# A change to a kernel

A Trainium2 kernel in raw Bass. Each change is traced through the code before it is run; then its result is given, and at the end why.

## The inputs

From the reference program:

~~~python
D_MODEL = 1024
BATCH = 1
SEQ = 256
DEPTH = 2
GRID_W = 64
D_MIX = D_MODEL
GROUP_W = D_MIX // 4
HEAD_DIM = 64
CONV_A_WIDTH = 31
GQA_HEADS = GROUP_W // HEAD_DIM
GQA_KV_HEADS = 2
CHUNK = 128
SGU_GROUPS = GROUP_W // HEAD_DIM
SGU_GROUP_DIM = GROUP_W // SGU_GROUPS
MLA_HEADS = GROUP_W // HEAD_DIM
MLA_Q_LORA = 3 * D_MODEL // 16
MLA_KV_LORA = D_MODEL // 8
MLA_NOPE = 64
MLA_ROPE = 32
MLA_V = GROUP_W // MLA_HEADS
Q_BLOCK = 128
ROPE_THETA = 10000.0
D_FF = 2816
FFN_CONV_WIDTH = 3
DEEPNORM_ALPHA = (2 * DEPTH) ** 0.25
DEEPNORM_BETA = (8 * DEPTH) ** -0.25
LN_EPS = 1e-5
RMS_EPS = 1e-6
SPLIT_SIZES = (2 * GROUP_W,
               GQA_HEADS * HEAD_DIM,
               GQA_KV_HEADS * HEAD_DIM,
               GQA_KV_HEADS * HEAD_DIM,
               2 * GROUP_W,
               MLA_Q_LORA,
               MLA_KV_LORA,
               MLA_ROPE)
D_IN_PROJ = sum(SPLIT_SIZES)
FFN_RESIDUAL = 0.5
SSD_HEADS = 16
SSD_HEAD_DIM = 64
SSD_GROUPS = 2
BLOCK = 128
def setup_inputs(seed=0):
    out = dict(first_inputs(seed))
    for name, value in second_inputs(seed + 1).items():
        if name != "x":
            out[name + "_2"] = value
    return out
def setup_inputs(seed=0):
    import zlib
    import numpy as np
    out = dict(_drawn_inputs(seed))
    spreads = {}
    factors = {'conv_a_b': 6.826,
     'ln_a_g': 8.0,
     'ln_a_b': 8.0,
     'qk_norm_q': 8.0,
     'qk_norm_k': 8.0,
     'sgu_ln_g': 8.0,
     'sgu_ln_b': 8.0,
     'sgu_b': 8.0,
     'mla_q_norm': 8.0,
     'mla_kv_norm': 8.0,
     'ffn_conv_b': 5.047,
     'mem_norm_2': 7.318,
     'mem_knorm_2': 8.0,
     'ssd_conv_b_2': 3.876,
     'attn_bqkv_2': 4.558,
     'attn_qnorm_2': 7.924,
     'attn_knorm_2': 8.0,
     'attn_sinks_2': 117.503,
     'attn_bo_2': 4.145,
     'xattn_norm_2': 8.0,
     'xattn_qnorm_2': 8.0}
    for name, (base, spread) in spreads.items():
        noise = np.random.default_rng([zlib.crc32(name.encode()), seed]).standard_normal(out[name].shape)
        drawn = base * np.exp(spread * noise) if base else spread * noise
        out[name] = __import__('jax').numpy.asarray(drawn.astype(out[name].dtype))
    for name, factor in factors.items():
        out[name] = (out[name] * factor).astype(out[name].dtype)
    return out
~~~

## The kernel

This version passes the check below. Parts that the changes do not touch are left out, as marked.

~~~python
from contextlib import ExitStack
import numpy as np
import concourse.bass as bass
from concourse import mybir
ALU = mybir.AluOpType
ACT = mybir.ActivationFunctionType
F32 = mybir.dt.float32
F32R = mybir.dt.float32r
AX_X = mybir.AxisListType.X
P = 128
T = 256
TT = T // P
D = 1024
KT = D // P
HALF = 512
# ... lines 16 to 18 left out
UNIT = 2048
RING = 3
# ... lines 21 to 31 left out
MASKED = -1e30
def constant_columns():
# ... lines 34 to 40 stand in the diff
        out[name] = (at, w)
        at += w
    return out, at
def constants():
    cols, total = constant_columns()
    c = np.zeros((P, total), np.float32)
    def put(name, a):
        at, w = cols[name]
        a = np.asarray(a, np.float32)
        c[:a.shape[0], at:at + w] = a
    def rope(head_dim, t):
# ... lines 52 to 56 left out
        cos = np.zeros((head_dim, len(t)), np.float32)
        sin = np.zeros((head_dim, len(t)), np.float32)
        rot = np.zeros((head_dim, head_dim), np.float32)
# ... lines 60 to 69 left out
    eye = np.eye(P)
# ... lines 71 to 75 left out
    cos, sin, rot = rope(64, t)
    put("rope_cos", np.tile(cos, (2, 1)))
    put("rope_sin", np.tile(sin, (2, 1)))
    rot2 = np.kron(np.eye(2), rot)
    put("rot_q", rot2.T)
    for v in range(2):
        dup = np.zeros((P, P))
        for b in range(2):
            dup[64 * b:64 * b + 64, 64 * v:64 * v + 64] = np.eye(64)
# ... lines 85 to 96 stand in the diff
    k = np.arange(2 * P)[None, :]
    dist = i + P - k
    ok = (dist >= 0) & (dist < P)
    band = np.where(ok, dist, -MASKED)
    put("band", np.concatenate([band[:, P:], band], axis=1))
    put("pool_count", np.tile(np.concatenate(
        [np.float32(1) / np.minimum(t[:POOL_PAD] + 1, w).astype(np.float32) for w in POOL_WINDOWS])[None], (P, 1)))
    put("slopes", np.tile(np.repeat([-2.0 ** (-8.0 * (h + 1) / 16) for h in range(16)], TT)[None], (P, 1)))
# ... lines 105 to 122 left out
        at = 0
# ... lines 124 to 128 left out
RAW_UNITS = {"mla0": "m0.mv", "mla1": "m1.mv", "pool": "spo3"}
IN_ORDER = (0, 1, 2, 3, 6, 7, 4, 5)
OUT_ORDER = (1, 2, 3, 0)
# ... lines 132 to 134 left out
SSD_OUT_ORDER = (4, 5, 6, 7, 0, 1, 2, 3)
# ... lines 136 to 138 left out
        out += [(f"{tag}.gate{c}", 1), (f"{tag}.up{c}", 1), (f"{tag}.down{c - 1}", 1)]
    return out + [(f"{tag}.down{NCHUNK - 1}", 1)]
# ... lines 141 to 147 stand in the diff
        units += ffn_units(f"ffn1.{l}")
        if l == 0:
            units += [(f"ssd{j}", 1) for j in SSD_ORDER] + [("pool", 1)] + [(f"ssdout{j}", 1) for j in SSD_OUT_ORDER]
        else:
            units += [(f"qkv{j}", 1) for j in QKV_ORDER] + [(f"swaout{j}", 1) for j in range(4)]
# ... lines 153 to 155 left out
    place, landed, q = {}, [0] * RING, 0
    for n, (name, dmas) in enumerate(units):
        landed[n % RING] += 16 * dmas
        raw = name in RAW_UNITS
        place[name] = (n, n % RING, landed[n % RING], None if raw else q)
# ... lines 161 to 165 left out
    def next(self, sem, k=1):
        key = id(sem)
        self.value[key] = self.value.get(key, 0) + k
        if self.turn is None:
            return self.value[key]
        assert key in self.per, "a semaphore that the loop doesn't declare"
        return self.turn * self.per[key] + self.value[key]
# ... lines 173 to 184 left out
    def claim(self, bank, name):
        self.fills[bank] += 1
        assert name not in self.of, name
        self.of[name] = (bank, self.fills[bank])
        return self.fills[bank]
def attention_heads(kind, buf, l=0):
    heads = []
# ... lines 192 to 223 left out
def mixed_block_kernel(nc, inp, consts, mem_dram, out, upto=None):
    cols, ncols = constant_columns()
    ngroups, prow = parameter_rows()
    place = weight_units()
    names = Names()
    with ExitStack() as ctx:
        def sb(name, shape, dt=F32):
            return ctx.enter_context(nc.sbuf_tensor(name, shape, dt))
        def sem(name):
            return ctx.enter_context(nc.semaphore(name))
        bank = [ctx.enter_context(nc.psum_tensor(f"bank{b}", [P, HALF], F32)) for b in range(8)]
        raw = sb("raw", [P, RING, UNIT])
# ... lines 236 to 240 left out
        act_hi = sb("act_hi", [P, 2, 2, T], F32R)
        act_lo = sb("act_lo", [P, 2, 2, T], F32R)
        mix = sb("mix", [P, 2 * KT, T])
# ... lines 244 to 247 left out
        wide = sb("wide", [P, 2, D])
        st = sb("st", [P, 64])
        eps = sb("eps", [P, 4])
        bn = sb("bn", [P, TT, 2, 6])
        mv = sb("mv", [P, TT, 2])
        sd = sb("sd", [P, TT])
        rs = sb("rs", [P, 4])
# ... lines 255 to 305 left out
        c_s = carve("mixer", TT, 256)
        sgu_wt = carve("mixer", 4, P)
        sgu_ln = carve("mixer", 2, 256)
        sgu_b = carve("mixer", 2, P, at=0)
# ... lines 310 to 320 stand in the diff
        m_dev = carve("mixer", TT)
# ... lines 322 to 370 left out
        def cst(name):
            a, w = cols[name]
            return con[:, a:a + w]
# ... lines 374 to 379 left out
        act_split = sem("act_split")
# ... lines 381 to 384 left out
        unit_passed = sem("unit_passed")
        bank_full = [sem(f"bank_full{b}") for b in range(8)]
# ... lines 387 to 395 left out
        wide_in = sem("wide_in")
        wide_used = sem("wide_used")
        x_done = sem("x_done")
        small_in = sem("small_in")
        z_ready = sem("z_ready")
        sd_ready = sem("sd_ready")
        var_ready = sem("var_ready")
        center_ready = sem("center_ready")
        silu_ready = sem("silu_ready")
        conv_ready = sem("conv_ready")
# ... lines 406 to 408 left out
        sq_ready = sem("sq_ready")
# ... lines 410 to 416 stand in the diff
        sv_ready = sem("sv_ready")
# ... lines 418 to 435 left out
        xlo_ready = sem("xlo_ready")
# ... lines 437 to 442 stand in the diff
        RESIDUAL |= {("xattn_norm_2", 0): ("ssd.out", 1.0), ("xattn_norm_2", 1): ("swa.out", 1.0)}
        RESIDUAL |= {("ffn2_norm_2", l): (f"xo{l}", 1.0) for l in range(2)}
        RESIDUAL |= {("ffn1_norm_2", 1): ("ffn2.0", "r"), ("store", 0): ("ffn2.1", "r")}
        RESIDUAL |= {("mix", l): (f"m{l}.out", None) for l in range(2)}
        RESIDUAL |= {("ffn", l): (f"conv{l}", None) for l in range(2)}
        AFTER = {name: key for key, (name, _) in RESIDUAL.items()}
        DEFERRED = [("ffn2_norm_2", 0), ("ffn1_norm_2", 1), ("ffn2_norm_2", 1), ("xattn_norm_2", 0), ("xattn_norm_2", 1)]
        ORDER = [(tt, h) for tt in range(TT) for h in range(2)]
# ... lines 451 to 485 left out
        SMALL_AT, at = {}, 0
# ... lines 487 to 518 left out
        def _(pe):
            seen = Count()
            mm = pe.matmul
            def claim(b, name):
                n = names.claim(b, name)
                if n >= 2:
                    pe.wait_ge(bank_drained[b], n - 1)
                return bank[b]
            def taken(name):
                b, n = names.of[name]
                pe.wait_ge(bank_drained[b], n)
# ... lines 530 to 608 left out
            NEXT_FFN = {f"mix{l}": f"conv{l}" for l in range(2)} | {"ffn1": "ffn1.0", "ffn1_norm_21": "ffn1.1"}
# ... lines 610 to 635 left out
            def finish_rows(tag, bank_done):
# ... lines 637 to 650 left out
                nxt = NEXT_FFN.get(f"{key[0]}{key[1]}")
# ... lines 652 to 665 left out
            act = (act_hi, act_lo)
            def out_banks(tag):
# ... lines 668 to 675 stand in the diff
                def rows_of(tt, h):
# ... lines 677 to 686 left out
            def out_rows(units, tag):
                out_banks(tag)
                for u in range(len(units)):
                    rows_of = out_unit(units, u)
# ... lines 691 to 730 left out
            def ffn_any(tag, prev, scaled):
# ... lines 732 to 754 left out
                def down(k, c, turns, last=False):
# ... lines 756 to 758 left out
                    def rows_of(tt, h):
# ... lines 760 to 836 left out
            def mixer(l):
# ... lines 838 to 886 left out
                def scores(p):
                    for i in range(2):
                        claim(i, f"{t}.s{p}{i}")
                    for tt in range(TT):
                        for i in range(2):
                            dst = bank[i][:, T * tt:T * tt + T]
                            if p < 2:
                                r = 64 * i
# ... lines 895 to 903 stand in the diff
                    pe.wait_ge(prob_ready, seen.next(prob_ready))
# ... lines 905 to 913 left out
                def outputs(p):
# ... lines 915 to 924 left out
                def branch_c():
# ... lines 926 to 935 left out
                def mean_a():
                    pe.wait_ge(conv_ready, seen.next(conv_ready))
                    claim(0, f"{t}.amean")
                    for j in range(2):
                        ins = mm(bank[0][:, 0:T], cst("mean256"), a_acc[:, j, :], start=j == 0, stop=j == 1)
                    ins.then_inc(bank_full[0], 1)
                def variance_a():
                    pe.wait_ge(asq_ready, seen.next(asq_ready))
                    claim(1, f"{t}.avar")
                    for j in range(2):
                        ins = mm(bank[1][:, 0:T], cst("mean256"), a_sq[:, j, :], start=j == 0, stop=j == 1)
                    ins.then_inc(bank_full[1], 1)
                pe.wait_ge(rot_ready, seen.next(rot_ready))
# ... lines 949 to 952 left out
                uq, uq2 = w[:, 0:384], w[0:64, 384:768]
                ukv, sw = w[:, 768:1280], w[:, 1280:1792]
                claim(4, f"{t}.sw")
                for g in range(4):
                    ins = first(pe.transpose(bank[4][:, P * g:P * g + P], sw[:, P * g:P * g + P], ident))
# ... lines 958 to 1021 stand in the diff
                turned("mix_norm_20")
# ... lines 1023 to 1086 left out
                def outputs(g):
# ... lines 1088 to 1195 left out
                def turn_probs(p):
                    pe.wait_ge(prob_ready, seen.next(prob_ready))
                    for e in range(2):
                        claim(2 + e, f"w.p{p}{e}")
                        for i in range(3):
                            ins = pe.transpose(bank[2 + e][:, P * i:P * i + P],
                                               w_prob[:, 2 * (p % 3) + e, P * i:P * i + P], ident)
                        ins.then_inc(bank_full[2 + e], 1)
# ... lines 1204 to 1288 left out
        def _(act):
            seen = Count()
            def step(ins):
                ins.then_inc(act_step, 1)
                act.wait_ge(act_step, seen.next(act_step))
            def full(name):
                b, n = names.of[name]
                act.wait_ge(bank_full[b], n)
                return bank[b]
            def taken(name):
                b, n = names.of[name]
                act.wait_ge(bank_drained[b], n)
            def drained(name, ins):
                ins.then_inc(bank_drained[names.of[name][0]], 1)
            def copy(dst, src):
                return act.activation(dst, src, ACT.Copy)
            split_next = [0]
            def split():
                q = split_next[0]
                split_next[0] += 1
                slot, value, begun, n = split_waits(q)
                act.wait_ge(landed[slot], value)
                if begun is not None:
                    act.wait_ge(unit_passed, begun)
                copy(w_hi[:, q % RING, 0:n], raw[:, slot, 0:n]).then_inc(hi_ready, 1)
# ... lines 1314 to 1471 left out
            def attention(heads, tag, behind={}):
                def result(h):
                    d = heads[h]
                    if d["last"]:
                        g = sum(e["last"] for e in heads[:h])
                        b = full(f"{tag}.o{g}")
                        if len(d["v"]) == 2:
                            drained(f"{tag}.o{g}", copy(mix[:, d["tile"]:d["tile"] + 2, :], b[:, :]))
                        else:
                            drained(f"{tag}.o{g}", copy(mix[:, d["tile"], :], b[:, 0:T]))
# ... lines 1482 to 1504 left out
            def mixer(l):
# ... lines 1506 to 1549 left out
                def turned_pair(p):
                    for i in range(2):
                        b = full(f"{t}.p{p}{i}")
                        drained(f"{t}.p{p}{i}", copy(prob_t[:, i, :], b[:, :]))
# ... lines 1554 to 1560 stand in the diff
                def deviation_a():
                    b = full(f"{t}.avar")
                    drained(f"{t}.avar", act.activation(a_sd[:, :], b[:, 0:T], ACT.Sqrt, bias=eps[:, 0:1]))
                def activate_a():
                    act.wait_ge(anorm_ready, seen.next(anorm_ready))
                    for j in range(2):
                        ins = act.activation(mix[:, j, :], a_acc[:, j, :], ACT.Silu,
                                             scale=par_col("ln_a_g", 2 * l + j), bias=par_col("ln_a_b", 2 * l + j))
# ... lines 1569 to 1608 stand in the diff
                    b = full(f"sp{k}")
# ... lines 1610 to 1614 left out
                    drained(f"sp{k}", ins)
                def turned_inputs(tt):
                    for h in range(2):
                        b = full(f"sxt{tt}{h}")
                        drained(f"sxt{tt}{h}", copy(s_xtok[:, tt, HALF * h:HALF * h + HALF], b[:, :]))
                def decays(hp):
                    taken(f"srow{hp}")
                    act.activation(s_seg[:, hp % 2, :], s_seg[:, hp % 2, :], ACT.Exp).then_inc(seg_exp, 1)
# ... lines 1623 to 1750 left out
                def turned_pair(p):
                    for e in range(2):
                        b = full(f"w.p{p}{e}")
                        drained(f"w.p{p}{e}", copy(w_pt[:, e, :], b[:, 0:3 * P]))
                def result(p):
                    act.wait_ge(even_rows, seen.next(even_rows))
                    b = full(f"w.o{p}")
                    drained(f"w.o{p}", copy(mix[:, p, :], b[:, 0:T]))
# ... lines 1759 to 1807 left out
        def _(dve):
            seen = Count()
            def step(ins):
                ins.then_inc(vec_step, 1)
                dve.wait_ge(vec_step, seen.next(vec_step))
            def full(name):
                b, n = names.of[name]
                dve.wait_ge(bank_full[b], n)
                return bank[b]
            def taken(name):
                b, n = names.of[name]
                dve.wait_ge(bank_drained[b], n)
            def drained(name, ins):
                ins.then_inc(bank_drained[names.of[name][0]], 1)
            def stt(out, in0, scalar, in1, op0, op1):
                return dve.scalar_tensor_tensor(out=out, in0=in0, scalar=scalar, in1=in1, op0=op0, op1=op1)
            def tt_(out, in0, in1, op):
                return dve.tensor_tensor(out=out, in0=in0, in1=in1, op=op)
            def spread(ap, n):
                return ap.unsqueeze(1).broadcast_to([ap.shape[0], n, ap.shape[1]])
            def over(ap, n):
                return ap.unsqueeze(2).broadcast_to([ap.shape[0], ap.shape[1], n])
            def two(ap):
                return ap.rearrange("p (a b) -> p a b", a=2)
            split_next = [0]
            split_late = []
            def split():
                q = split_next[0]
                split_next[0] += 1
                slot, _, _, n = split_waits(q)
                dve.wait_ge(hi_ready, q + 1)
                tt_(w_lo[:, q % RING, 0:n], raw[:, slot, 0:n], w_hi[:, q % RING, 0:n].bitcast(F32),
                    ALU.subtract).then_inc(unit_split, 1)
# ... lines 1841 to 1889 left out
            def stats_half(tt, h, src):
                dve.bn_stats(bn[:, tt, h, :], src[:, HALF * h:HALF * h + HALF]).then_inc(vec_step, 1)
                seen.next(vec_step)
            def aggregate(tt):
                dve.wait_ge(vec_step, seen.next(vec_step, 0))
                dve.bn_aggr(mv[:, tt, :], bn[:, tt, :, :]).then_inc(var_ready, 1)
            def inverse(tt):
                dve.wait_ge(sd_ready, seen.next(sd_ready))
                step(dve.reciprocal(rs[:, tt:tt + 1], sd[:, tt:tt + 1]))
            def center_scale(tt, dst, src):
                inverse(tt)
                return dve.tensor_scalar(dst, src, mv[:, tt, 0:1], rs[:, tt:tt + 1], ALU.subtract, ALU.mult)
            def head_norm(tag, h, raw, dst, gain, done):
# ... lines 1903 to 1908 left out
            def start():
# ... lines 1910 to 1940 left out
                def cols(name, l):
                    g, at, _ = prow[name]
                    return par[:, g, at + KT * l:at + KT * l + KT]
# ... lines 1944 to 2100 left out
            def attention(heads, tag, behind={}):
# ... lines 2102 to 2111 left out
                def finish(h):
                    d = heads[h]
                    taken(f"{tag}.s{h}")
                    step(dve.reciprocal(rsum[:, h % 2, :], expsum[:, h % 2, :]))
                    for t in range(TT):
                        part = prob[:, h % 2, d["at"][t]:d["at"][t] + d["keys"][t]]
                        ins = dve.tensor_scalar(part, part, rsum[:, h % 2, t:t + 1], None, ALU.mult)
                    ins.then_inc(prob_ready, 1)
                maxima(0)
                for h in range(len(heads)):
                    if h + 1 < len(heads):
                        maxima(h + 1)
                    finish(h)
                    if h in behind:
# ... lines 2126 to 2133 stand in the diff
                taken(f"{t}.a")
                g = prow[f"conv_a_w{l}"][0]
                for j in range(2):
                    dve.tensor_scalar(a_acc[:, j, :], a_pad[:, j, 0:T], par[:, g, j:j + 1],
                                      par_col("conv_a_b", 2 * l + j), ALU.mult, ALU.add).then_inc(vec_step, 1)
                done = seen.next(vec_step, 2)
                def taps(tap0, turns, done):
                    with dve.Fori(0, turns, 1) as i:
                        for k in range(2):
                            for j in range(2):
                                dve.wait_ge(vec_step, i * 4 + done - 1 + 2 * k + j)
                                stt(a_acc[:, j, :], a_pad[:, j, bass.ds(i * 2 + tap0 + k, T)],
                                    par[:, g, bass.ds(i * 4 + 2 * (tap0 + k) + j, 1)], a_acc[:, j, :],
                                    ALU.mult, ALU.add).then_inc(vec_step, 1)
# ... lines 2148 to 2150 left out
                def more_taps(tap0, turns):
                    taps(tap0, turns, seen.next(vec_step, 0))
                split()
# ... lines 2154 to 2159 stand in the diff
                step(dve.reciprocal(g_sd[:, 2, :], g_sd[:, 2, :]))
                taken(f"{t}.kv")
                stt(g_raw[:, 2, :], g_raw[:, 2, :], par_col("qk_norm_k", l), g_sd[:, 2, :],
# ... lines 2163 to 2169 stand in the diff
                b = full(f"{t}.krot")
                drained(f"{t}.krot", tt_(g_sd[:, 0:2, :], two(b[:, :]), spread(cst("rope_sin"), 2), ALU.mult))
                b = full(f"{t}.kdup")
                drained(f"{t}.kdup", tt_(g_k[:, :, :], two(b[:, :]), spread(cst("rope_cos"), 2), ALU.mult))
                taken(f"{t}.kdup")
                tt_(g_q[:, :, :], g_q[:, :, :], g_t[:, :, :], ALU.add)
                tt_(g_k[:, :, :], g_k[:, :, :], g_sd[:, 0:2, :], ALU.add).then_inc(rot_ready, 1)
# ... lines 2177 to 2193 left out
                def finish(p):
# ... lines 2195 to 2203 left out
                def value_stats():
                    taken(f"{t}.sv")
                    for tt in range(TT):
                        ins = dve.bn_stats(bn[:, tt, 0, :], c_s[:, tt, :])
                    step(ins)
# ... lines 2209 to 2234 stand in the diff
                    drained(f"{t}.c", tt_(g_t[:, :, :].rearrange("p j (n c) -> p j n c", n=TT),
                                          b[:, :].rearrange("p (j n c) -> p j n c", j=2, n=TT),
                                          sgu_b[:, :, :].unsqueeze(2).broadcast_to([P, 2, TT, P]), ALU.add))
                    taken(f"{t}.c")
                    step(tt_(mix[:, 4:6, :], g_t[:, :, :], c_u[:, :, :], ALU.mult))
                def center_a():
                    b = full(f"{t}.amean")
                    drained(f"{t}.amean", tt_(a_acc[:, :, :], a_acc[:, :, :], spread(b[:, 0:T], 2), ALU.subtract))
                def scale_a():
                    taken(f"{t}.avar")
                    step(dve.reciprocal(a_sd[:, :], a_sd[:, :]))
                    tt_(a_acc[:, :, :], a_acc[:, :, :], spread(a_sd[:, :], 2), ALU.mult).then_inc(anorm_ready, 1)
                def operand(u, *what):
                    for w in what:
                        taken(f"{t}.{w}")
                    if u >= 2:
# ... lines 2251 to 2287 stand in the diff
                for j in range(6):
# ... lines 2289 to 2302 left out
                dve.wait_ge(small_in, SMALL_AT["ssd"])
# ... lines 2304 to 2484 left out
                def operand(u):
                    for j in range(2):
                        taken(f"w.o{2 * u + j}")
                    if u >= 2:
                        dve.wait_ge(unit_passed, place[f"swaout{u - 2}"][0] + 2)
                    split_operand(u % 2, mix[:, 2 * u:2 * u + 2, :])
# ... lines 2491 to 2543 left out
        def _(pool):
            seen = Count()
            def step(ins):
                ins.then_inc(pool_step, 1)
                pool.wait_ge(pool_step, seen.next(pool_step))
            def full(name):
                b, n = names.of[name]
                pool.wait_ge(bank_full[b], n)
            def load_wide(gain, bias):
                for i, src in enumerate((gain, bias)):
                    pool.dma_start(wide[:, i, :], src.partition_broadcast(P)).then_inc(wide_in, 16)
                seen.next(wide_in, 32)
            def apply_wide(next_load, z_count, behind):
# ... lines 2557 to 2564 left out
                ins.then_inc(x_done, 1)
                pool.wait_ge(x_done, seen.next(x_done))
                pool.sem_inc(wide_used, 1)
                load_wide(*next_load)
            def start():
                pool.wait_ge(x_in, 16 * TT)
                load_wide(inp["ln_in_g"], inp["ln_in_b"])
                seen.next(z_ready, TT)
                pool.wait_ge(mem_ready, 4)
                pool.dma_start(mem_dram[0], work[:, WORK - 4096:WORK - 2048]).then_inc(mem_out, 16)
                for j in range(4):
# ... lines 2576 to 2582 stand in the diff
                    for i in range(2):
                        pool.dma_start(wide[0:16, i, :],
                                       consts[0:16, cols["pick"][0] + D * i:cols["pick"][0] + D * i + D]
                                       ).then_inc(wide_in, 16)
# ... lines 2587 to 2595 stand in the diff
                t = f"m{l}"
                full(f"{t}.a")
                pool.wait_ge(mem_out, 32)
                for i, name in enumerate(("sgu_ln_g", "sgu_ln_b")):
                    pool.dma_start(sgu_ln[:, i, :], inp[name][l].partition_broadcast(P)).then_inc(small_in, 16)
                b, n = names.of[f"{t}.a"]
                pool.wait_ge(bank_drained[b], n)
# ... lines 2603 to 2614 stand in the diff
                    pool.dma_start(s_head[:, i, :], inp[name][0].partition_broadcast(P)).then_inc(small_in, 16)
# ... lines 2616 to 2618 left out
                def skip():
                    pool.wait_ge(small_in, SMALL_AT["ssd"])
# ... lines 2621 to 2663 left out
        def _(sp):
# ... lines 2665 to 2688 left out
            def start():
                sp.dma_start(memx[:, :, :], inp["mem_2"][0].rearrange("(t p) d -> p t d", p=P)).then_inc(memx_in, 16)
                sp.wait_ge(stage_clear, 1)
                for dst, src in stage_loads(True):
                    sp.dma_start(dst, src).then_inc(early_in, 16)
                late, sent = stage_loads(False), 0
                for j in range(8):
                    columns(f"mem{j}", inp["mem_wkv_2"], 256 * j, 256)
                    if j == 2:
                        for tt in range(TT):
                            sp.dma_start(x[:, tt, :], inp["x"][0, P * tt:P * tt + P, :]).then_inc(x_in, 16)
                    if j >= 2:
                        upto_row = STAGE_DMAS * (j - 1) // 6
                        for dst, src in late[sent:upto_row]:
                            sp.dma_start(dst, src).then_inc(stage_in, 16)
                        sent = upto_row
            def mixer(l):
                w = inp["w_in"][l]
                for j in IN_ORDER:
# ... lines 2708 to 2716 stand in the diff
                    rows(f"out{l}.{j}", inp["w_out"][l], 2 * P * j)
            def stream_ffn(tag, w_up, w_down):
                up = w_up.rearrange("(k p) n -> p k n", p=P)
                down = w_down.rearrange("(r p) n -> p r n", p=P)
                _, s0, _, q0 = place[f"{tag}.gate0"]
                columns(f"{tag}.gate0", w_up, 0, 256)
                columns(f"{tag}.up0", w_up, DFF, 256)
                def load(k, i, dst_rows, src):
                    s = (s0 + k) % RING
                    sp.wait_ge(unit_split, q0 + k - RING + 1 if i is None else i * 6 + q0 + k - RING + 1)
                    sp.dma_start(raw[:, s, :].rearrange("p (a b) -> p a b", a=dst_rows), src).then_inc(landed[s], 16)
# ... lines 2728 to 2736 left out
            def ffn(kind, l):
# ... lines 2738 to 2782 left out
    inp = {n: nc.dram_tensor(f"in_{n}", arrays[f"in_{n}"].shape, F32, kind="ExternalInput").ap() for n in INPUTS}
# ... lines 2784 to 2796 left out
~~~

## The check

Each version is built for the chip and then run in the instruction-level simulator with its race detector on. The run must end, and the outputs must be finite and agree with the reference within bounds. A version can fail by a data race, a semaphore race, a deadlock, NaN or inf, wrong values, a read of memory that it has not written, or a refusal by the build. The simulator fills memory that was never written with NaN and refuses most reads of bytes that still belong to an earlier tile. The race detector takes semaphore waits and drains, with what follows from them, as order. Queue order serves between TensorE's matmuls and transposes, except in the row-tile case below; on another engine it does not order a compute instruction's write after an earlier compute instruction's read, whatever the distance. It also counts as data races, when nothing orders them, two engines on one PSUM bank and 32-partition quadrant, reads included; two matmuls from different row tiles of one tiling mode into one bank and quadrant; and two Pool instructions in which different Q7 cores both read or both write the same 16 partitions, the cores being counted from each operand's start partition. A wait on an engine's compute instruction covers its earlier compute instructions. Most reads of SBUF or PSUM bytes last written under another tensor's name are refused, padding included.

## Change 1, to the kernel above

~~~diff
--- before.py
+++ after.py
@@ -34,7 +34,7 @@
     widths = [("ident", 128), ("ones", 128), ("mean256", 128), ("mean64", 128),
               ("rope_cos", 256), ("rope_sin", 256), ("rot_q", 128),
               ("dup0", 128), ("dup1", 128), ("rotdup0", 128), ("rotdup1", 128),
-              ("mla_cos", 256), ("mla_sin", 256), ("mla_rot", 96),
+              ("mla_cos", 256), ("mla_sin", 256), ("mla_rot", 128), ("mla_dup", 128), ("mla_rotdup", 128),
               ("upto", 128), ("after_mask", 128), ("band", 384), ("pool_count", 64), ("slopes", 32), ("pick", 2048)]
     at, out = 0, {}
     for name, w in widths:
@@ -85,12 +85,12 @@
         put(f"dup{v}", dup.T)
         put(f"rotdup{v}", (dup @ rot2).T)
     cos, sin, rot = rope(32, t)
-    at, w = cols["mla_cos"]
-    c[64:96, at:at + w] = cos
-    at, w = cols["mla_sin"]
-    c[64:96, at:at + w] = sin
-    at, w = cols["mla_rot"]
-    c[64:96, at + 64:at + 96] = rot.T
+    put("mla_cos", np.tile(cos, (4, 1)))
+    put("mla_sin", np.tile(sin, (4, 1)))
+    put("mla_rot", np.kron(np.eye(4), rot.T))
+    for name, a in (("mla_dup", np.eye(32)), ("mla_rotdup", rot.T)):
+        at, w = cols[name]
+        c[64:96, at:at + w] = np.tile(a, (1, 4))
     i, j = np.arange(P)[:, None], np.arange(P)[None, :]
     put("upto", i <= j)
     put("after_mask", np.where(i <= j, 0.0, MASKED))
@@ -141,7 +141,7 @@
 def weight_units():
     units = [(f"mem{j}", 1) for j in range(8)]
     for l in range(2):
-        units += [(f"in{l}.{j}", 1) for j in IN_ORDER] + [(f"mla{l}", 4)]
+        units += [(f"in{l}.{j}", 1) for j in IN_ORDER] + [(f"mla{l}", 9)]
         units += [(f"out{l}.{j}", 1) for j in OUT_ORDER]
         units += ffn_units(f"conv{l}")
     for l in range(2):
@@ -310,11 +310,13 @@
         m_c = carve("mixer", 3, T)
         m_sd = carve("mixer", 2, T)
         m_sq = g_sq
-        m_q = carve("mixer", 4, T, at=512)
-        m_k = carve("mixer", 4, T, at=1536)
+        m_qn = carve("mixer", 2, T, at=512)
+        m_kn = carve("mixer", 2, T, at=1024)
+        m_r = carve("mixer", 2, T, at=1536)
         m_v = carve("mixer", TT, 256, at=2560)
         m_kr = carve("mixer", T)
-        m_t = carve("mixer", 2, HALF, at=3072)
+        m_t = carve("mixer", 2, T, at=3072)
+        m_qr = carve("mixer", T, at=3584)
         pair_prob = (prob, g_prob)
         g_dev = carve("mixer", 4, TT)
         g_qs = carve("mixer", 4, TT)
@@ -410,7 +412,7 @@
         headsd_ready = sem("headsd_ready")
         norm_ready = sem("norm_ready")
         rot_ready = sem("rot_ready")
-        svn_ready = sem("svn_ready")
+        rounded = sem("rounded")
         max_ready = sem("max_ready")
         exp_ready = sem("exp_ready")
         prob_ready = sem("prob_ready")
@@ -437,6 +439,8 @@
         row_ready = sem("row_ready")
         qsum_ready = sem("qsum_ready")
         even_rows = sem("even_rows")
+        half_full = sem("half_full")
+        turned_ready = sem("turned_ready")
         gain_ready = sem("gain_ready")
         zgate_ready = sem("zgate_ready")
         RESIDUAL = {("mix_norm_2", l): (f"ffn1.{l}", "r") for l in range(2)}
@@ -668,8 +672,12 @@
                 for tt in range(TT):
                     for h in range(2):
                         claim(4 + 2 * tt + h, f"{tag}.{tt}{h}")
-            def out_unit(units, u):
-                pe.wait_ge(act_split, seen.next(act_split))
+            def out_unit(units, u, halves=None):
+                if halves is None:
+                    pe.wait_ge(act_split, seen.next(act_split))
+                else:
+                    for name in halves:
+                        taken(name)
                 w = weights(units[u], (2, D))
                 first = First()
                 end = u == len(units) - 1
@@ -895,9 +903,17 @@
                                 ins = mm(dst, g_q[r:r + 64, p, P * tt:P * tt + P], g_k[r:r + 64, p, :],
                                          start=True, stop=True)
                             else:
-                                h = 2 * (p - 2) + i
-                                ins = mm(dst, m_q[0:96, h, P * tt:P * tt + P], m_k[0:96, h, :],
-                                         start=True, stop=True)
+                                r = 64 * i
+                                mm(dst, m_qn[r:r + 64, p - 2, P * tt:P * tt + P], m_kn[r:r + 64, p - 2, :],
+                                   start=True, stop=False)
+                            if p < 2 and tt == TT - 1:
+                                ins.then_inc(bank_full[i], 1)
+                        if p < 2:
+                            continue
+                        for i in range(2):
+                            r = 64 * i + 32 * (p - 2)
+                            ins = mm(bank[i][:, T * tt:T * tt + T], m_r[r:r + 32, 0, P * tt:P * tt + P],
+                                     m_r[r:r + 32, 1, :], start=False, stop=True)
                             if tt == TT - 1:
                                 ins.then_inc(bank_full[i], 1)
                 def turn_probs(p):
@@ -958,64 +974,62 @@
                 ins.then_inc(bank_full[4], 1)
                 scores(1)
                 taken(f"{t}.cq")
+                def up_project(dst, cols):
+                    mm(dst, cols(uq), m_c[:, 0, :], start=True, stop=False)
+                    return mm(dst, cols(uq2), m_c[0:64, 1, :], start=False, stop=True)
+                claim(5, f"{t}.mr")
+                up_project(bank[5][:, 0:T], lambda w: w[:, 256:384]).then_inc(half_full, 1)
+                mm(bank[5][:, T:2 * T], cst("mla_dup")[64:96, :], m_kr[64:96, :], start=True,
+                   stop=True).then_inc(bank_full[5], 1)
+                claim(6, f"{t}.mrr")
+                mm(bank[6][:, T:2 * T], cst("mla_rotdup")[64:96, :], m_kr[64:96, :], start=True, stop=True)
+                turn_probs(0)
+                claim(7, f"{t}.mq")
                 for hp in range(2):
-                    b = 5 + hp
-                    claim(b, f"{t}.mq{hp}")
-                    for j in range(2):
-                        h = 2 * hp + j
-                        mm(bank[b][0:96, T * j:T * j + T], uq[:, 96 * h:96 * h + 96], m_c[:, 0, :],
-                           start=True, stop=False)
-                        ins = mm(bank[b][0:96, T * j:T * j + T], uq2[:, 96 * h:96 * h + 96], m_c[0:64, 1, :],
-                                 start=False, stop=True)
-                    ins.then_inc(bank_full[b], 1)
+                    ins = up_project(bank[7][:, T * hp:T * hp + T],
+                                     lambda w: w[:, P * hp:P * hp + P])
+                ins.then_inc(bank_full[7], 1)
+                pe.wait_ge(turned_ready, seen.next(turned_ready))
+                mm(bank[6][:, 0:T], cst("mla_rot"), m_qr, start=True, stop=True).then_inc(bank_full[6], 1)
                 pe.wait_ge(latent_ready, seen.next(latent_ready))
+                claim(4, f"{t}.mk")
                 for hp in range(2):
-                    b = (7, 4)[hp]
-                    claim(b, f"{t}.mk{hp}")
-                    for j in range(2):
-                        h = 2 * hp + j
-                        ins = mm(bank[b][0:64, T * j:T * j + T], ukv[:, P * h:P * h + 64], m_c[:, 2, :],
-                                 start=True, stop=True)
-                    ins.then_inc(bank_full[b], 1)
-                claim(5, f"{t}.mv")
+                    ins = mm(bank[4][:, T * hp:T * hp + T], ukv[:, P * hp:P * hp + P], m_c[:, 2, :],
+                             start=True, stop=True)
+                ins.then_inc(bank_full[4], 1)
+                outputs(0)
+                claim(3, f"{t}.mv")
                 for tt in range(TT):
-                    ins = mm(bank[5][:, 256 * tt:256 * tt + 256], m_c[:, 2, P * tt:P * tt + P],
-                             ukv.rearrange("p (h c) -> p h c", h=4)[:, :, 64:128], start=True, stop=True)
-                ins.then_inc(bank_full[5], 1)
-                turn_probs(0)
-                rot = cst("mla_rot")[64:96, :]
-                for hp in range(2):
-                    taken(f"{t}.mq{hp}")
-                    claim(6 + hp, f"{t}.mqr{hp}")
-                    mm(bank[6 + hp][0:96, :], rot, m_q[64:96, 2 * hp:2 * hp + 2, :], start=True,
-                       stop=True).then_inc(bank_full[6 + hp], 1)
-                claim(4, f"{t}.mkr")
-                mm(bank[4][0:96, 0:T], rot, m_kr[64:96, :], start=True, stop=True).then_inc(bank_full[4], 1)
-                outputs(0)
+                    ins = mm(bank[3][:, 256 * tt:256 * tt + 256], m_c[:, 2, P * tt:P * tt + P],
+                             ukv[:, 256:512], start=True, stop=True)
+                ins.then_inc(bank_full[3], 1)
                 turn_probs(1)
-                branch_c()
-                outputs(1)
-                units = [f"out{l}.{j}" for j in OUT_ORDER]
-                def out_rows_of(u):
-                    rows_of = out_unit(units, u)
-                    for tt, h in ORDER:
-                        rows_of(tt, h)
-                taken(f"{t}.mv")
+                taken(f"{t}.mk")
                 pe.wait_ge(rot_ready, seen.next(rot_ready))
                 scores(2)
+                outputs(1)
+                branch_c()
+                units = [f"out{l}.{j}" for j in OUT_ORDER]
                 out_banks(f"{t}.out")
-                out_rows_of(0)
+                rows_of = out_unit(units, 0, (f"{t}.o0", f"{t}.o1"))
+                rows_of(0, 0)
+                rows_of(0, 1)
                 scores(3)
-                out_rows_of(1)
+                rows_of(1, 0)
+                rows_of(1, 1)
                 turn_probs(2)
+                rows_of = out_unit(units, 1)
+                rows_of(0, 0)
+                rows_of(0, 1)
                 outputs(2)
                 turn_probs(3)
+                mean_a()
+                rows_of(1, 0)
                 outputs(3)
-                mean_a()
-                rows_of = out_unit(units, 2)
+                variance_a()
+                rows_of(1, 1)
+                rows_of = out_unit(units, 2, (f"{t}.o2", f"{t}.o3"))
                 for tt, h in ORDER:
-                    if (tt, h) == (1, 0):
-                        variance_a()
                     rows_of(tt, h)
                 finish_rows(f"{t}.out", out_unit(units, 3))
             def ssd():
@@ -1554,7 +1568,9 @@
                 def result(p):
                     act.wait_ge(even_rows, seen.next(even_rows))
                     b = full(f"{t}.o{p}")
-                    drained(f"{t}.o{p}", copy(mix[:, 2 + p if p < 2 else 4 + p, :], b[:, 0:T]))
+                    if p == 2:
+                        act.wait_ge(unit_passed, place[f"out{l}.{OUT_ORDER[0]}"][0] + 2)
+                    copy(act_hi[:, 0, p % 2, :], b[:, 0:T]).then_inc(rounded, 1)
                 def squares_a():
                     taken(f"{t}.amean")
                     act.activation(a_sq[:, :, :], a_acc[:, :, :], ACT.Square).then_inc(asq_ready, 1)
@@ -1569,40 +1585,40 @@
                     ins.then_inc(branch_a, 1)
                 exponentials(0)
                 split()
+                b = full(f"{t}.sv")
+                drained(f"{t}.sv", act.activation(c_s[:, :, :], b[:, :], ACT.Gelu_apprx_tanh))
                 b = full(f"{t}.u")
                 drained(f"{t}.u", act.activation(c_u[:, :, :], b[:, :], ACT.Gelu_apprx_tanh))
-                b = full(f"{t}.sv")
-                drained(f"{t}.sv", act.activation(c_s[:, :, :], b[:, :], ACT.Gelu_apprx_tanh))
                 b = full(f"{t}.sw")
                 drained(f"{t}.sw", copy(sgu_wt[:, :, :], b[:, :]))
+                act.wait_ge(half_full, seen.next(half_full))
+                copy(m_qr, bank[5][:, 0:T]).then_inc(turned_ready, 1)
+                turned_pair(0)
                 act.wait_ge(var_ready, seen.next(var_ready))
                 act.activation(sd[:, 0:TT], mv[:, :, 1], ACT.Sqrt, bias=eps[:, 0:1]).then_inc(sd_ready, 1)
                 exponentials(1)
-                for hp in range(2):
-                    b = full(f"{t}.mq{hp}")
-                    drained(f"{t}.mq{hp}", copy(m_q[0:96, 2 * hp:2 * hp + 2, :], b[0:96, :]))
-                for hp in range(2):
-                    b = full(f"{t}.mk{hp}")
-                    drained(f"{t}.mk{hp}", copy(m_k[0:64, 2 * hp:2 * hp + 2, :], b[0:64, :]))
+                result(0)
+                b = full(f"{t}.mq")
+                drained(f"{t}.mq", copy(m_qn[:, :, :], b[:, :]))
+                b = full(f"{t}.mk")
+                drained(f"{t}.mk", copy(m_kn[:, :, :], b[:, :]))
                 b = full(f"{t}.mv")
                 drained(f"{t}.mv", copy(m_v[:, :, :], b[:, :]))
-                turned_pair(0)
-                split()
-                result(0)
                 turned_pair(1)
+                split()
                 result(1)
                 exponentials(2)
-                split()
                 exponentials(3)
-                split()
                 turned_pair(2)
+                split()
+                split()
                 result(2)
                 turned_pair(3)
+                squares_a()
                 result(3)
-                squares_a()
                 deviation_a()
-                split()
                 activate_a()
+                split()
                 split()
             def ssd():
                 def pool_input(k):
@@ -2126,8 +2142,14 @@
                         behind[h]()
             def mixer(l):
                 t = f"m{l}"
-                split()
-                split()
+                def gain_rows(tt):
+                    step(tt_(x[:, tt, :], z[:, tt, :], wide[:, 0, :], ALU.mult))
+                def bias_rows(tt):
+                    return tt_(x[:, tt, :], x[:, tt, :], wide[:, 1, :], ALU.add)
+                split()
+                split()
+                dve.wait_ge(wide_in, 32 * (1 + 2 * l))
+                gain_rows(0)
                 taken(f"{t}.ag")
                 b = full(f"{t}.a")
                 drained(f"{t}.a", tt_(a_pad[:, :, PAD_A:PAD_A + T], two(b[:, :]), two(gate_a[:, :]), ALU.mult))
@@ -2154,6 +2176,7 @@
                 taps(1, 2, done)
                 split()
                 more_taps(5, 3)
+                more_taps(11, 3)
                 split()
                 dve.wait_ge(mem_out, 32)
                 taken(f"{t}.kms")
@@ -2163,7 +2186,7 @@
                     ALU.mult, ALU.mult).then_inc(norm_ready, 1)
                 dve.wait_ge(norm_ready, seen.next(norm_ready))
                 split()
-                more_taps(11, 1)
+                more_taps(17, 1)
                 b = full(f"{t}.qrot")
                 drained(f"{t}.qrot", tt_(g_t[:, :, :], two(b[:, :]), spread(cst("rope_sin"), 2), ALU.mult))
                 tt_(g_q[:, :, :], g_raw[:, 0:2, :], spread(cst("rope_cos"), 2), ALU.mult)
@@ -2209,26 +2232,28 @@
                     for tt in range(TT):
                         ins = dve.bn_aggr(mv[:, tt, :], bn[:, tt, 0, :])
                     ins.then_inc(var_ready, 1)
+                    dve.wait_ge(var_ready, seen.next(var_ready))
+                    dve.wait_ge(small_in, SMALL_AT[t])
+                    for tt in range(TT):
+                        step(stt(c_s[:, tt, :], c_s[:, tt, :], mv[:, tt, 0:1], sgu_ln[:, 0, :], ALU.subtract, ALU.mult))
                 def value_norm():
                     dve.wait_ge(sd_ready, seen.next(sd_ready))
                     step(dve.reciprocal(rs[:, 0:TT], sd[:, 0:TT]))
                     for tt in range(TT):
-                        ins = dve.tensor_scalar(c_s[:, tt, :], c_s[:, tt, :], mv[:, tt, 0:1], rs[:, tt:tt + 1],
-                                                ALU.subtract, ALU.mult)
-                    ins.then_inc(svn_ready, 1)
+                        ins = stt(c_s[:, tt, :], c_s[:, tt, :], rs[:, tt:tt + 1], sgu_ln[:, 1, :], ALU.mult, ALU.add)
+                    ins.then_inc(sv_ready, 1)
                 def latent_rope():
-                    for hp in range(2):
-                        b = full(f"{t}.mqr{hp}")
-                        drained(f"{t}.mqr{hp}", tt_(two(m_t[64:96, hp, :]), two(b[64:96, :]),
-                                                    spread(cst("mla_sin")[64:96, :], 2), ALU.mult))
-                    tt_(m_q[64:96, :, :], m_q[64:96, :, :], spread(cst("mla_cos")[64:96, :], 4), ALU.mult)
-                    b = full(f"{t}.mkr")
-                    drained(f"{t}.mkr", tt_(m_sd[64:96, 0, :], b[64:96, 0:T], cst("mla_sin")[64:96, :], ALU.mult))
-                    step(tt_(m_kr[64:96, :], m_kr[64:96, :], cst("mla_cos")[64:96, :], ALU.mult))
-                    tt_(m_q[64:96, :, :], m_q[64:96, :, :],
-                        m_t[64:96, :, :].rearrange("p a (b c) -> p (a b) c", b=2), ALU.add)
-                    tt_(m_k[64:96, :, :], spread(m_kr[64:96, :], 4), spread(m_sd[64:96, 0, :], 4),
-                        ALU.add).then_inc(rot_ready, 1)
+                    b = full(f"{t}.mr")
+                    drained(f"{t}.mr", tt_(m_r[:, :, :], two(b[:, :]), spread(cst("mla_cos"), 2), ALU.mult))
+                    b = full(f"{t}.mrr")
+                    drained(f"{t}.mrr", tt_(m_t[:, :, :], two(b[:, :]), spread(cst("mla_sin"), 2), ALU.mult))
+                    taken(f"{t}.mr")
+                    taken(f"{t}.mrr")
+                    tt_(m_r[:, :, :], m_r[:, :, :], m_t[:, :, :], ALU.add).then_inc(rot_ready, 1)
+                def low_half(p):
+                    dve.wait_ge(rounded, seen.next(rounded))
+                    drained(f"{t}.o{p}", tt_(act_lo[:, 0, p % 2, :], bank[2][:, 0:T],
+                                             act_hi[:, 0, p % 2, :].bitcast(F32), ALU.subtract))
                 def gate_c():
                     b = full(f"{t}.c")
                     dve.wait_ge(small_in, SMALL_AT[t])
@@ -2251,37 +2276,41 @@
                         dve.wait_ge(unit_passed, place[f"out{l}.{OUT_ORDER[u - 2]}"][0] + 2)
                     k = 2 * OUT_ORDER[u]
                     split_operand(u % 2, mix[:, k:k + 2, :])
-                more_taps(13, 1)
+                more_taps(19, 1)
                 maxima(0)
-                more_taps(15, 2)
+                more_taps(21, 1)
+                finish(0)
                 split()
                 value_stats()
                 maxima(1)
-                finish(0)
                 value_norm()
-                more_taps(19, 1)
+                latent_rope()
+                low_half(0)
                 finish(1)
-                more_taps(21, 2)
-                latent_rope()
-                operand(0, "o0", "o1")
+                more_taps(23, 2)
                 maxima(2)
+                low_half(1)
                 gate_c()
                 operand(1, "c")
                 split()
                 finish(2)
-                more_taps(25, 1)
+                more_taps(27, 1)
                 maxima(3)
-                split()
+                more_taps(29, 1)
+                dve.memset(st[:, 34:35], 0.0).then_inc(conv_ready, 1)
                 finish(3)
-                more_taps(27, 2)
-                dve.memset(st[:, 34:35], 0.0).then_inc(conv_ready, 1)
-                split()
-                operand(2, "o2", "o3")
+                split()
+                low_half(2)
                 center_a()
                 split()
+                low_half(3)
+                step(bias_rows(0))
                 scale_a()
+                gain_rows(1)
                 dve.wait_ge(branch_a, l + 1)
                 operand(3)
+                bias_rows(1).then_inc(x_done, 1)
+                split()
                 split_late.append(True)
             def ssd():
                 split()
@@ -2576,7 +2605,7 @@
                     b, n = names.of[f"memv{j}"]
                     pool.wait_ge(bank_drained[b], n)
                 pool.dma_start(mem_dram[1], work[:, WORK - 2048:WORK]).then_inc(mem_out, 16)
-                apply_wide((inp["ln_mix_g"][0], inp["ln_mix_b"][0]), TT, f"in0.{IN_ORDER[2]}")
+                seen.next(z_ready, TT)
             def norm(tag, l):
                 if (tag, l) == ("ffn", 1):
                     pool.wait_ge(wide_used, 4 + TT)
@@ -2587,9 +2616,11 @@
                     seen.next(wide_in, 32)
                     seen.next(z_ready, 3)
                 elif tag in ("mix", "ffn"):
-                    nxt = {("mix", 0): ("ffn", 0), ("ffn", 0): ("mix", 1), ("mix", 1): ("ffn", 1)}[tag, l]
-                    apply_wide((inp[f"ln_{nxt[0]}_g"][nxt[1]], inp[f"ln_{nxt[0]}_b"][nxt[1]]), 3,
-                               f"conv{l}.gate1" if tag == "mix" else f"in1.{IN_ORDER[2]}")
+                    if tag == "ffn":
+                        seen.next(z_ready, 3)
+                        return
+                    nxt = ("ffn", l)
+                    apply_wide((inp[f"ln_{nxt[0]}_g"][nxt[1]], inp[f"ln_{nxt[0]}_b"][nxt[1]]), 3, f"conv{l}.gate1")
                 elif tag == "mix_norm_2":
                     seen.next(z_ready, 3)
             def mixer(l):
@@ -2603,12 +2634,9 @@
                 for i in range(2):
                     pool.dma_start(sgu_b[64 * i:64 * i + 64, :, :],
                                    inp["sgu_b"][l, i:4:2, :].partition_broadcast(64)).then_inc(small_in, 16)
-                pool.wait_ge(small_in, SMALL_AT[t])
-                pool.wait_ge(svn_ready, seen.next(svn_ready))
-                def both(i):
-                    return sgu_ln[:, i, :].unsqueeze(1).broadcast_to([P, TT, 256])
-                step(pool.tensor_tensor(out=c_s[:, :, :], in0=c_s[:, :, :], in1=both(0), op=ALU.mult))
-                pool.tensor_tensor(out=c_s[:, :, :], in0=c_s[:, :, :], in1=both(1), op=ALU.add).then_inc(sv_ready, 1)
+                pool.wait_ge(x_done, seen.next(x_done))
+                pool.sem_inc(wide_used, 1)
+                load_wide(inp["ln_mix_g"][l], inp["ln_mix_b"][l])
             def ssd():
                 full("sx0")
                 for i, name in enumerate(("ssd_dt_bias_2", "ssd_a_log_2", "ssd_d_2")):
@@ -2708,9 +2736,17 @@
                     columns(f"in{l}.{j}", w, *((1728, 160) if j == 7 else (256 * j, 256)))
                 name = f"mla{l}"
                 s, k = turn_for(name), place[name][1]
-                sp.dma_start(raw[:, k, 0:384], inp["mla_w_uq"][l, 0:P, :]).then_inc(s, 16)
-                sp.dma_start(raw[0:64, k, 384:768], inp["mla_w_uq"][l, P:192, :]).then_inc(s, 16)
-                sp.dma_start(raw[:, k, 768:1280], inp["mla_w_ukv"][l]).then_inc(s, 16)
+                def heads(w):
+                    return w.rearrange("p (h c) -> p h c", h=4)
+                for rows_at, m, at in ((0, P, 0), (P, 64, 384)):
+                    uq = inp["mla_w_uq"][l, rows_at:rows_at + m, :]
+                    sp.dma_start(heads(raw[0:m, k, at:at + 256]), heads(uq)[:, :, 0:64]).then_inc(s, 16)
+                    for i in range(2):
+                        sp.dma_start(raw[0:m, k, at + 256 + 64 * i:at + 320 + 64 * i].rearrange("p (b c) -> p b c", b=2),
+                                     heads(uq)[:, i:4:2, 64:96]).then_inc(s, 16)
+                for j in range(2):
+                    sp.dma_start(heads(raw[:, k, 768 + 256 * j:1024 + 256 * j]),
+                                 heads(inp["mla_w_ukv"][l])[:, :, 64 * j:64 * j + 64]).then_inc(s, 16)
                 sp.dma_start(raw[:, k, 1280:1792].rearrange("p (g q) -> p g q", g=4),
                              inp["sgu_w"][l].rearrange("g p q -> p g q")).then_inc(s, 16)
                 for j in OUT_ORDER:
~~~

### Trace

1. Hunks in diff order.
- Constants: `mla_rot` widens from 96 to 128; `mla_dup` and `mla_rotdup` are added (rows 64:96); cos, sin and rot are tiled four times.
- `weight_units`: the `mla` unit now counts 9 DMAs.
- Carves: `m_qn`, `m_kn`, `m_r` and `m_qr` replace `m_q` and `m_k`; `m_t` shrinks.
- Semaphores: `svn_ready` leaves; `rounded`, `half_full` and `turned_ready` arrive.
- PE `out_unit`: optional `halves` replaces the `act_split` wait.
- PE `scores`: for p >= 2, a K=64 matmul and then a K=32 accumulation in banks 0 and 1.
- PE mixer: banks 5 (`mr`), 6 (`mrr`), 7 (`mq`), 4 (`mk`) and 3 (`mv`), with a new order of outputs.
- ACT: `result` writes `act_hi`; bank 5 is copied to `m_qr`; queue reordered.
- DVE: wide gain and bias rows, `value_stats` with the SGU gain and `value_norm` with the SGU bias, new `latent_rope`, `low_half`, taps re-spaced.
- Pool: `apply_wide` removed for two norms; Pool's SGU arithmetic replaced by a wide load.
- SP: 9 `mla` loads.

2. Constants. Are the dimensions consistent? `mla_dup` is `np.tile(eye32, (1, 4))`, which is 32 by 128 and fits the width of 128. `np.kron(np.eye(4), rot.T)` is 128 by 128, also matching. The `ncols` total grows by 32 + 128 + 128 = 288 fp32, or 1152 bytes per partition if `con` holds all of them. The allocation is not printed, so no space total can be formed.

3. DMA count. For each of two row blocks there is one nope load and two rope loads, giving 6; two `ukv` loads make 8; `sgu_w` makes 9. This agrees with `(f"mla{l}", 9)`. Column ranges for `uq` are 0:256 and 256:384, then 384:640 and 640:768 for the second block; `ukv` is 768:1280. These match the slices `uq, uq2 = w[:, 0:384], w[0:64, 384:768]`.

4. Rope order. `heads(uq)[:, i:4:2, 64:96]` puts heads 0,2 in the first 64 columns and heads 1,3 in the next. For p=2, i=1 (head 1), r = 64, the third 32-block is head 1. For p=3, i=0 (head 2), r = 32 is head 2. The head mapping is right.

5. Score accumulation. Does `start=True` at tt=1 wreck tt=0? The rope matmul of tt=0 is issued before it, so that group is complete. The Trainium skill's PSUM page says `first_mm` clears bits and not data, so columns 0:256 survive. In bank 0 the nope matmuls are all of a 64-row shape and the rope matmuls all of a 32-row shape on one row tile per p; no two row tiles of one mode share the bank in a pass.

6. Bank 5. PE runs
`up_project(bank[5][:, 0:T], ...).then_inc(half_full, 1)`
and then at once
`mm(bank[5][:, T:2 * T], cst("mla_dup")[64:96, :], m_kr[64:96, :], ...).then_inc(bank_full[5], 1)`.
ACT runs `act.wait_ge(half_full, seen.next(half_full))` and then `copy(m_qr, bank[5][:, 0:T])`. In layer 0 the wait is for value 1, met when the second up-projection matmul completes. Is the `mla_dup` matmul ordered with that ACT read?

7. What can order them? For "matmul first", ACT would need `bank_full[5]` for `mr` or the increment of a later PE matmul or transpose; the nearest waits in front of the copy are `full(sv)`, `full(u)`, `full(sw)` and `half_full`. `sw` is bank 4 and is issued before `scores(1)`; the other two also precede. None follows the `mla_dup` matmul. For "copy first", PE would need `turned_ready`; that wait comes much later, after `turn_probs(0)` and `mq`. Between the two bank-5 instructions PE waits for nothing.

8. Do disjoint columns save it? The outputs are 0:256 and 256:512 fp32, both inside the one 2 KiB bank, and both cover partitions 0 to 127, hence all four quadrants. The skill's PSUM page says disjoint columns of one bank and quadrant still collide, reads included. The check counts such a pair as a data race. With `half_full` the ACT read is released precisely while the `mla_dup` matmul may be in flight. This is a fault in both layers.

9. Does bank 6 repeat it? `mla_rotdup` and `mla_rot` both come from PE, and DVE reads after `full(mrr)`, whose increment sits on the later matmul. `latent_rope` reads bank 5 after `full(mr)`, on a different bank from PE's work then. This place is sound.

10. Bank 2 halves. `result(p)` reads bank 2, increments `rounded`; `low_half` waits on `rounded` before reading the same bank and increments the drain. ACT and DVE reads are thereby in sequence. In `out_unit(units, 0, ...)`, PE takes both drains, which implies both the high and the low halves exist. For p=2, ACT waits `unit_passed` before overwriting `act_hi` slot 0, and p=3 follows behind that wait.

11. Deadlock. Does PE's wait on `turned_ready` close a cycle? ACT reaches the copy after `exponentials(0)`, which needs `maxima(0)`, and the `u`, `sv` and `sw` banks, all issued by PE before. `turn_probs(0)` needs `finish(0)`, which DVE reaches before `value_stats`. `value_norm` needs `sd`, which ACT makes after `turned_pair(0)`, already served. `low_half(0)` needs `outputs(0)`, which needs `mk` issued on PE first; no printed cycle appears.

12. Taps and wide. Old tap turns total 2+3+1+1+2+1+2+1+2 = 15; new turns are 2+3+3+1+1+1+2+1+1 = 15, with starts 1, 5, 11, 17, 19, 21, 23, 27, 29, so all 30 are covered. For `wide_in`, layer 0 expects 32 (`ln_in`); layer 1 expects 96, after `ln_in`, mix 0 and ffn 0 loads, which matches the calls.

13. SGU norm. `(c_s - mean) * gain`, then `* rs + bias` equals the old form. The Pool work's `small_in` wait moved to `value_stats`, before `sgu_ln` is read.

14. Weighing. The surviving fault is bank 5, with a PE write and an ACT read of one bank and quadrants that no semaphore orders. It is unordered on every schedule and arises in layer 0. The carve details that are not printed could hide another fault, but nothing visible comes earlier. The forecast is that the race detector will report a PSUM bank conflict between the `mla_dup` matmul and the `m_qr` copy.

Verdict before the run: it fails with a data race (chance of passing: 8 in 100).

### Result

The version failed with a data race.

~~~text
PsumBankConflict: PSUM bank conflict (core 0): Activation READ(bank5) and the earlier PE WRITE(bank5) both use PSUM bank 5, partitions 0-31, and nothing orders them: the earlier instruction is PE instruction #870 and engine Activation is only synchronized with PE instructions through #869.
Prior Instruction I-1003 :  PE Matmult out=[dt.float32@bank5_set+256:[[512, 128], [1, 256]]] in=[dt.float32@work_set+981308:[[15104, 32], [1, 256]], dt.float32@con_set+213248:[[3296, 32], [1, 128]]] start_tensor_calc=True stop_tensor_calc=True tile_size=(32, 128) tile_position=(64, 0)  update:S[bank_full5]++1
Current Instruction I-7636 : ACT Activation wait:S[half_full]>=1 out=[dt.float32@work_set+3584:[[15104, 128], [1, 256]]] in=[dt.float32@bank5_set:[[512, 128], [1, 256]], 0, 1, 0] func=ActivationFunctionType.Copy  update:S[turned_ready]++1
~~~

## Trying a fix

Steps 6 to 8 found it: PE instruction #870 is the `mla_dup` matmul into columns 256 to 511 of bank 5; `half_full` covers only #869, the up-projection. ACT's `m_qr` copy must wait for `full(f"{t}.mr")`, whose increment #870 carries; `half_full` then goes.

~~~diff
--- before.py
+++ after.py
@@ -440,5 +440,4 @@
         qsum_ready = sem("qsum_ready")
         even_rows = sem("even_rows")
-        half_full = sem("half_full")
         turned_ready = sem("turned_ready")
         gain_ready = sem("gain_ready")
@@ -979,5 +978,5 @@
                     return mm(dst, cols(uq2), m_c[0:64, 1, :], start=False, stop=True)
                 claim(5, f"{t}.mr")
-                up_project(bank[5][:, 0:T], lambda w: w[:, 256:384]).then_inc(half_full, 1)
+                up_project(bank[5][:, 0:T], lambda w: w[:, 256:384])
                 mm(bank[5][:, T:2 * T], cst("mla_dup")[64:96, :], m_kr[64:96, :], start=True,
                    stop=True).then_inc(bank_full[5], 1)
@@ -1592,6 +1591,6 @@
                 b = full(f"{t}.sw")
                 drained(f"{t}.sw", copy(sgu_wt[:, :, :], b[:, :]))
-                act.wait_ge(half_full, seen.next(half_full))
-                copy(m_qr, bank[5][:, 0:T]).then_inc(turned_ready, 1)
+                b = full(f"{t}.mr")
+                copy(m_qr, b[:, 0:T]).then_inc(turned_ready, 1)
                 turned_pair(0)
                 act.wait_ge(var_ready, seen.next(var_ready))
~~~

The wait now covers both PE writes of bank 5. DVE's read in `latent_rope` follows `sd_ready`, which ACT raises after the copy, so the two readers stay ordered. PE issues the `mla_dup` matmul before it waits for `turned_ready`, so no cycle arises, and `bank_full[5]` keeps one increment per claim. The main risk is a second fault in the reordered queues, the reused `mixer` space or left-out lines; a pass is more likely than not. Chance of passing: 70 in 100.

The patched version failed with a data race.

~~~text
RaceCondition: Single-core race (core 0)
READ(mv) without proper synchronization with prior op WRITE(mv) which is DVE instruction #139, but this READ is only synchronized with DVE instructions through #138.
Prior Instruction I-9746 : DVE BNStatsAggregate wait:S[vec_step]>=69 out=[dt.float32@mv_set:[[4, 128], [1, 2]]] in=[dt.float32@bn_set:[[24, 128], [1, 6]]] 
Current Instruction I-9750 : DVE TensorScalarPtr wait:S[small_in]>=64 out=[dt.float32@work_set+11836:[[15104, 128], [1, 256]]] in=[dt.float32@work_set+11836:[[15104, 128], [1, 256]], dt.float32@mv_set:[[4, 128], [1, 1]], dt.float32@work_set+12860:[[15104, 128], [1, 256]]] op0=AluOpType.subtract reverse0=False op1=AluOpType.mult reverse1=False apply_transpose=False is_tensor_scalar_addr=False is_scalar_tensor_tensor=True is_tensor_tensor_scan=False negate_second_output=False  update:S[vec_step]++1
~~~

### A second try, on top of the first

The bank 5 fault is gone; a second fault that it hid now shows. DVE instruction #139 is the `bn_aggr` for `tt` 0, writing `mv`. The `stt` that change 1 adds to `value_stats` reads `mv` while synchronized only through #138. In front stands `dve.wait_ge(var_ready, seen.next(var_ready))`, but DVE's `seen` never counted `var_ready` in printed code: `aggregate` raises it in the earlier norms without `seen.next`. The wait therefore most likely asks for 1, long reached. A repair needs a wait on this layer's aggregates. `step(ins)` supplies it through `vec_step`, which DVE does count. `var_ready` then moves to the last `stt`: ACT's wait on it covers the aggregates and both `stt`, and DVE's `sd_ready` wait returns that order to `value_norm`.

~~~diff
--- before.py
+++ after.py
@@ -2231,9 +2231,9 @@
                     for tt in range(TT):
                         ins = dve.bn_aggr(mv[:, tt, :], bn[:, tt, 0, :])
-                    ins.then_inc(var_ready, 1)
-                    dve.wait_ge(var_ready, seen.next(var_ready))
+                    step(ins)
                     dve.wait_ge(small_in, SMALL_AT[t])
                     for tt in range(TT):
-                        step(stt(c_s[:, tt, :], c_s[:, tt, :], mv[:, tt, 0:1], sgu_ln[:, 0, :], ALU.subtract, ALU.mult))
+                        ins = stt(c_s[:, tt, :], c_s[:, tt, :], mv[:, tt, 0:1], sgu_ln[:, 0, :], ALU.subtract, ALU.mult)
+                    ins.then_inc(var_ready, 1)
                 def value_norm():
                     dve.wait_ge(sd_ready, seen.next(sd_ready))
~~~

`step(ins)` waits for the last aggregate and so covers #139 in both layers. `value_stats` still raises `var_ready` once per layer, so ACT's counts hold, and `vec_step` stays counted at each call of the taps. ACT's square root now also follows `small_in`, whose loads Pool issues before its `x_done` wait, so no cycle arises. The remaining risk is a further race later in the reordered DVE and ACT queues or in left-out lines. Chance of passing: 70 in 100.

The patched version passed the check.

The pass confirms both patches together, built and simulated without a chip run; neither race returned. They cure the faults and keep the change. The second adds order that ACT's square root does not need: it follows `small_in` and both `stt`, and gives up that overlap. "covers #139 in both layers" is inexact: #139 is one instruction of one layer. That the old wait asked for 1 was marked likely and rests on left-out lines; the message shows only that it did not cover #139. In the first try, "both PE writes of bank 5" are three matmuls, since `up_project` issues two.

## Why change 1 failed

The rule for bank 5 is in the stated check and in the Trainium skill's PSUM page: two engines on one bank and quadrant collide, disjoint columns included. Before the change, ACT's reads here waited through `full`, for an increment on the last matmul of a claim. By that page a chip is harmed too where the two overlap in time: it raises `PSUM_COLLISION` and the colliding read mostly returns wrong data (not run).

The second fault falls under another rule. A `wait_ge` orders a read only if its count cannot be reached without the write in question. With increments of 1 and no clear or decrement, as on `var_ready`, the count must therefore take in every increment that can come before the one that covers the write, whichever phase raises it. Queue order does not replace the wait: the skill's VectorE page says that the drain after each instruction does not make a same-engine read after a write safe. In that page's measurements one Vector instruction in between removed the stale read, and here the `bn_aggr` for `tt` 1 stands between #139 and the reported read, so a stale value on a chip is not shown. Before the change, DVE read `mv` here only in `value_norm`, after `sd_ready`, and ACT raised that after its own counted `var_ready` wait.

The trace in hindsight. Steps 6 to 8 decided the first fault, and the first result bears them out.

Step 13 compared the algebra of the new `stt` and the place of the `small_in` wait, but left `dve.wait_ge(var_ready, seen.next(var_ready))` untested. A search for every printed increment of `var_ready` would have led to `aggregate`, which raises it on DVE without advancing `seen`. Step 14 therefore weighed one fault where the diff held two.

Steps 7 and 11 lean on left-out lines for the earlier waits and `exponentials`. The version was built and reached the simulator, so the space that step 2 could not total was enough.

To carry over. When a change releases a reader on the first of several matmuls into one PSUM bank, check that no later matmul into that bank and quadrant is unordered with the read, since separate columns do not prevent a collision. When it adds a wait on an existing semaphore, check that the value waited for cannot be reached without the write that the wait is to cover, the increments of earlier phases included.
